# A change to a kernel

A Trainium2 kernel in raw Bass. Each change is traced through the code before it is run; then its result is given, and at the end why.

## The inputs

From the reference program:

~~~python
D_MODEL = 1024
BATCH = 1
SEQ = 256
DEPTH = 2
DEC_BATCH = 1
DEC_SEQ = 256
PAST_LEN = 128
N_EVEN = (DEPTH + 1) // 2
N_ODD = DEPTH // 2
ALPHA = (2.0 * DEPTH) ** 0.25
BETA = (8.0 * DEPTH) ** -0.25
LN_EPS = 1e-5
D_FF = 2816
CONV_W = 4
CONV_PAD_LEFT = 2
ML_WIDTH = D_MODEL
ML_HEADS = 4
ML_DH = ML_WIDTH // ML_HEADS
ML_QKV_BLOCK = 4
ML_NBLK = ML_WIDTH // ML_QKV_BLOCK
ML_CHUNK = 128
LRU_WIDTH = D_MODEL
LRU_BLOCKS = 16
LRU_BDIM = LRU_WIDTH // LRU_BLOCKS
LRU_C = 8.0
HG_HEADS = 8
HG_DH = 128
HG_WIDTH = HG_HEADS * HG_DH
HG_CHUNK = 16
RET_HEADS = 4
RET_DK = 256
RET_DV = 256
RET_QK_WIDTH = RET_HEADS * RET_DK
RET_WIDTH = RET_HEADS * RET_DV
RET_CHUNK = 128
ROPE_BASE = 10000.0
EVEN_SIZES = [ML_WIDTH, ML_WIDTH, LRU_WIDTH, LRU_WIDTH]
ODD_SIZES = [HG_WIDTH] * 5 + [RET_QK_WIDTH, RET_QK_WIDTH, RET_WIDTH, RET_WIDTH]
EVEN_IN = sum(EVEN_SIZES)
ODD_IN = sum(ODD_SIZES)
kernel_name = 'hybrid_bidir_mlstm_rglru_hgrn2_retnet_encoder'
~~~

The reference program's inputs, by name, type and shape:

~~~text
x_prompt: float32 [1, 256, 1024]
x_sample: float32 [1, 256, 1024]
ffn_a_w_in: float32 [2, 1024, 5632]
ffn_a_w_out: float32 [2, 2816, 1024]
ffn_b_w_in: float32 [2, 1024, 5632]
ffn_b_w_out: float32 [2, 2816, 1024]
ln_g: float32 [2, 3, 1024]
ln_b: float32 [2, 3, 1024]
ev_w_in: float32 [1, 1024, 4096]
ev_w_out: float32 [1, 2048, 1024]
ml_conv_w: float32 [1, 4, 1024]
ml_conv_b: float32 [1, 1024]
ml_wq: float32 [1, 256, 4, 4]
ml_wk: float32 [1, 256, 4, 4]
ml_wv: float32 [1, 256, 4, 4]
ml_w_ig: float32 [1, 2, 3072, 4]
ml_b_ig: float32 [1, 2, 4]
ml_w_fg: float32 [1, 2, 3072, 4]
ml_b_fg: float32 [1, 2, 4]
ml_norm_g: float32 [1, 1024]
lru_conv_w: float32 [1, 4, 1024]
lru_conv_b: float32 [1, 1024]
lru_w_a: float32 [1, 2, 16, 64, 64]
lru_b_a: float32 [1, 2, 1024]
lru_w_x: float32 [1, 2, 16, 64, 64]
lru_b_x: float32 [1, 2, 1024]
lru_lambda: float32 [1, 2, 1024]
od_w_in: float32 [1, 1024, 9216]
od_w_out: float32 [1, 2048, 1024]
hg_lb_logits: float32 [2, 1024]
hg_norm_g: float32 [1, 1024]
ret_norm_g: float32 [1, 1024]
~~~

## The kernel

This version passes the check below. Parts that the changes do not touch are left out, as marked.

~~~python
from contextlib import ExitStack
import concourse.bass as bass
import numpy as np
from concourse import mybir
F32 = mybir.dt.float32
F32R = mybir.dt.float32r
U8 = mybir.dt.uint8
ALU = mybir.AluOpType
ACT = mybir.ActivationFunctionType
P = 128
SEQS, L = 2, 256
T = SEQS * L
SB = L // P
NB = SEQS * SB
D = 1024
KD = D // P
# ... lines 17 to 24 left out
NH = 4
HT = 2
HG = 8
# ... lines 28 to 30 left out
SUB_POOL = (4, 5, 6, 7)
LOW_DVE = (4, 7)
# ... lines 33 to 38 stand in the diff
                  ("lb", 2 * KD), ("hg_g", KD), ("ret_g", KD)):
    VEC[_name] = sum(n for _, n in VEC.values()), _n
# ... lines 41 to 47 left out
def build(nc, a):
    off = [(nc.sbuf_base + 63) // 64 * 64]
    def at(name, shape, dt, where):
        return nc.alloc_sbuf_tensor_at(name, shape, dt, offset=where)
# ... lines 52 to 56 left out
    def sb(name, shape, dt=F32, area=off):
        t = at("sb_" + name, shape, dt, area[0])
        area[0] += size(shape, dt)
        assert area[0] <= nc.sbuf_usable_end, (name, area[0], nc.sbuf_usable_end)
        return t
    w4 = sb("w4", [P, 3, KD, 4])
# ... lines 63 to 70 left out
    con = sb("con", [P, NC - P])
    mean_r = sb("mean_r", [P, P], F32R)
# ... lines 73 to 79 stand in the diff
    gT = sb("gT", [P, 2, NB, NH])
    odd_area = [off[0]]
# ... lines 82 to 89 stand in the diff
    fa = [free]
    hh = sb("hh", [P, FT, T], F32R, fa)
    hl = sb("hl", [P, FT, T], F32R, fa)
    sg = sb("sg", [P, 2, T], F32, fa)
    hf = sb("hf", [P, 2, T], F32, fa)
    lt = at("sb_lt", [P, 4, T], F32, fa[0] - 4 * T * 4)
# ... lines 96 to 101 stand in the diff
    yB = ma[0]
    yhB = sb("yhB", [P, KD, T], F32R, ma)
    ylB = sb("ylB", [P, KD, T], F32R, ma)
    q_all = at("sb_q_all", [P, KD, T], F32, free)
    k_all = at("sb_k_all", [P, KD, T], F32, free + KD * T * 4)
    tmp = ma[0]
    va = [tmp]
    vT = sb("vT", [P, NB, D], F32, va)
    e0 = [ev_area[0] - 4 * T * 4]
    cc = sb("cc", [P, T], F32, e0)
    cv = sb("cv", [P, SEQS, L], F32, e0)
    gw = sb("gw", [P, 2, P], F32, e0)
    bd = sb("bd", [P, 3, P], F32, e0)
    assert e0[0] <= ev_area[0]
    e1 = [va[0]]
    gf = at("sb_gf", [NH, 2, T], F32, ev_area[0] - 2 * T * 4)
    th = sb("th", [P, 2, 2, T], F32, e1)
# ... lines 119 to 121 left out
    e2 = [e1[0]]
    lx = sb("lx", [P, SEQS, L], F32, e1)
# ... lines 124 to 130 stand in the diff
    rec = sb("rec", [P, 2, T], F32, e3)
    att = sb("att", [P, SEQS, SB, L], F32, e3)
# ... lines 133 to 138 left out
    gst = at("sb_gst", [P, KD, T], F32, yB + KD * T * 4)
    vst = at("sb_vst", [P, KD, NB, P], F32, yB)
# ... lines 141 to 145 left out
    KQ = sb("KQ", [P, 2, 2, T], F32, ha)
# ... lines 147 to 152 left out
    ks = sb("ks", [P, T], F32, ha)
# ... lines 154 to 181 left out
    with ExitStack() as ctx:
        ps = ctx.enter_context(nc.psum_tensor("ps", [P, 8, T], F32))
        def sem(name):
            return ctx.enter_context(nc.semaphore("s_" + name))
        const_in, odd_in, out_done = sem("const_in"), sem("odd_in"), sem("out_done")
        x_in = [[sem(f"x_in{q}_{k}") for k in range(0, KD, 2)] for q in range(SEQS)]
        raw_in, bd_in = [sem("raw_in0"), sem("raw_in1")], sem("bd_in")
        hi_done, lo_done, w_used = sem("hi_done"), sem("lo_done"), sem("w_used")
        prep_d, prep_a = sem("prep_d"), sem("prep_a")
        step_done = sem("step_done")
        y_done, mean_mm, sum_done, sq_done = sem("y_done"), sem("mean_mm"), sem("sum_done"), sem("sq_done")
        centre_in, mean_r_in = sem("centre_in"), sem("mean_r_in")
        var_mm, var_in, rstd_done = sem("var_mm"), sem("var_in"), sem("rstd_done")
        half_mm, y6_done, sq6_done = sem("half_mm"), sem("y6_done"), sem("sq6_done")
        msq_done, mean_ev, sub_done, sub_pool = sem("msq_done"), sem("mean_ev"), sem("sub_done"), sem("sub_pool")
        x_dve, x_act, xh_done, xl_pool, xl_dve = (sem(n) for n in ("x_dve", "x_act", "xh_done", "xl_pool", "xl_dve"))
        scaled = sem("scaled")
# ... lines 199 to 207 stand in the diff
            sem(n) for n in ("den_mm", "abs_done", "dmax_done", "att_done", "z_done"))
        pv_mm, hv_done, hsq_done = (sem(n) for n in ("pv_mm", "hv_done", "hsq_done"))
        hvar_mm, hvar_in, hrstd_done = sem("hvar_mm"), sem("hvar_in"), sem("hrstd_done")
        mix_done = sem("mix_done")
        lzero, lu_ev, lx_done, lg_mm, gelu_done, lt_done = (
            sem(n) for n in ("lzero", "lu_ev", "lx_done", "lg_mm", "gelu_done", "lt_done"))
        la_done, lw_done, lsq_done, lix_done = (
            sem(n) for n in ("la_done", "lw_done", "lsq_done", "lix_done"))
        a_sig, a_i, a_q, a_kq, a_g, a_vt_mm, a_vt = (
            sem(n) for n in ("a_sig", "a_i", "a_q", "a_kq", "a_g", "a_vt_mm", "a_vt"))
        a_diag_mm, a_diag, a_cp, a_lv_mm, a_up, a_pred = (
            sem(n) for n in ("a_diag_mm", "a_diag", "a_cp", "a_lv_mm", "a_up", "a_pred"))
        a_off_mm, a_off, a_pv, a_sq, a_var, a_vin, a_rstd = (
            sem(n) for n in ("a_off_mm", "a_off", "a_pv", "a_sq", "a_var", "a_vin", "a_rstd"))
        r_q, r_k, rv_ev, rg_ev, rvt_mm, rvt_ev, rqk_mm, ratt_done, rz_ev, rz_done = (
            sem(n) for n in ("r_q", "r_k", "rv_ev", "rg_ev", "rvt_mm", "rvt_ev", "rqk_mm", "ratt_done", "rz_ev",
                             "rz_done"))
        rsq_done = sem("rsq_done")
# ... lines 226 to 240 left out
        EV_F = (26, 27, 28, 29, 30, 33, 38, 39)
        EV_F_BANKS = (0, 1, 0, 1, 0, 1, 6, 0)
        LRU_BANKS, QKV_BANKS = (5, 3, 4, 7), (3, 4, 5)
# ... lines 244 to 322 left out
        def _(pool):
            pool.sem_inc(lo_done, 2)
            def lo(kt, sl):
                pool.wait_ge(hi_done, sl.n + 3)
                n = kt * P
                pool.tensor_tensor(wl[:, sl.par, 0:n], raw[:, sl.par, 0:n], wh[:, sl.par, 0:n].bitcast(F32),
                                   ALU.subtract).then_inc(lo_done, 1)
            def los(n, kt, n0, last, begun=False):
# ... lines 331 to 336 left out
                if last:
                    lo(last, Slot(n0, n // 2 - 1, 2, 2))
            def low_of_x(n, q, tiles):
                g = SEQS * n + q
                for k in tiles:
# ... lines 342 to 344 left out
                    pool.tensor_tensor(xl[:, k, part(q)], x[:, k, part(q)], xh[:, k, part(q)].bitcast(F32),
                                       ALU.subtract).then_inc(xl_pool, 1)
            def centre(ln):
                pool.wait_ge(mean_ev, ln + 1)
                pool.wait_ge(sq_done, KD * ln + KD - 1)
                for k in SUB_POOL:
                    pool.tensor_tensor(x[:, k, part(0)], x[:, k, part(0)], lt[:, 1, part(0)],
                                       ALU.subtract).then_inc(sub_pool, 1)
            for q in range(SEQS):
                lo(KD, Slot(0, 0, 2, q))
# ... lines 355 to 361 stand in the diff
                if kind == "ffn":
                    los(IN_SLOTS, KD, n0, KH, begun=True)
# ... lines 364 to 378 left out
        def _(pe):
            pe.sem_inc(w_used, 2)
            def proj_late(bank, kt, sl, rh, rl, between=()):
                pe.wait_ge(hi_done, sl.n + 3)
                out = ps[:, bank, :]
                for k in range(kt):
                    w_h = wh[:, sl.par, k * P:k * P + P]
                    pe.matmul(out, w_h, rh(k), start=k == 0, stop=False)
                    pe.matmul(out, w_h, rl(k), start=False, stop=False)
                    if k in between:
                        between[k]()
                pe.wait_ge(lo_done, sl.n + 3)
                for k in range(kt):
                    mm = pe.matmul(out, wl[:, sl.par, k * P:k * P + P], rh(k), start=False, stop=k == kt - 1)
                mm.then_inc(w_used, 1)
            def proj(bank, kt, sl, rh, rl, start=True, stop=True, ks=None):
                first, end = ks or (0, kt)
                if first == 0:
                    pe.wait_ge(hi_done, sl.n + 3)
                    pe.wait_ge(lo_done, sl.n + 3)
                out = ps[:, bank, :]
                for k in range(first, end):
                    w_h, w_l = (w[:, sl.par, k * P:k * P + P] for w in (wh, wl))
                    pe.matmul(out, w_h, rh(k), start=start and k == 0, stop=False)
                    pe.matmul(out, w_l, rh(k), start=False, stop=False)
                    mm = pe.matmul(out, w_h, rl(k), start=False, stop=stop and k == kt - 1)
                if end == kt:
                    mm.then_inc(w_used, 1)
# ... lines 407 to 414 left out
            def pair(banks, sls, n, rest=None):
# ... lines 416 to 461 left out
                for k in range(KD - 2, KD):
                    low_in(1, k)
                    mm = mul(0, 1, wh, xl, k, stop=k == KD - 1)
                mm.then_inc(w_used, 1)
                for k in range(KD):
                    mul(1, 1, wl, xh, k)
                    mm = mul(1, 1, wh, xl, k, stop=k == KD - 1)
# ... lines 469 to 480 left out
            def out_phase(ln, n0, kt, parts, second_half=None):
# ... lines 482 to 515 left out
                def half_of(b, q, first, end):
# ... lines 517 to 521 left out
                    for k in range(first, end):
# ... lines 523 to 526 left out
                        mm = pe.matmul(out, w_h, y_l, start=False, stop=k == kt - 1)
                    return mm
                def late_half(kh, between):
# ... lines 530 to 537 left out
                    for k in range(kt):
                        if k == kt - 4:
                            between()
                        mm = pe.matmul(out, wl[:, sl.par, k * P:k * P + P], rh(False)(k)[:, part(0)], start=False,
                                       stop=k == kt - 1)
                    return mm
                def half(q, kh, first, end):
                    sl, (rh, rl) = Slot(n0, last, 2 * per, per + kh), parts[kh]
                    out = ps[:, 5 - q, part(q)]
                    for k in range(first, end):
# ... lines 548 to 551 left out
                        mm = pe.matmul(out, w_h, y_l, start=False, stop=kh == per - 1 and k == kt - 1)
# ... lines 553 to 609 left out
            def even(n0, st, rest):
                def sl(j):
                    return Slot(n0, 0, 2, j)
                def lru_gates(t):
                    pe.wait_ge(lx_done, t + 1)
                    pe.wait_ge(bd_in, 32 * (t + 1))
                    for g, bank in enumerate(LRU_BANKS):
                        if t >= 1:
                            if g < 3:
                                pe.wait_ge((vt_ev, q_ev, k_ev)[g], t)
                            else:
                                pe.wait_ge(lt_done, 4 * t)
                        pe.matmul(ps[:, bank, :], lbd[:, g, :], lx[:].rearrange("p s t -> p (s t)"),
                                  start=True, stop=True).then_inc(lg_mm, 1)
                def inner(t):
                    bq, bk, bv = QKV_BANKS
                    u = um[:, :, 2:2 + L]
# ... lines 627 to 638 stand in the diff
                                       start=True, stop=True)
                    mm.then_inc(vt_mm, 1)
# ... lines 641 to 661 left out
                def keys_queries(h):
                    for q in range(SEQS):
                        for sb_ in range(SB):
                            for z in range(HT):
                                o = q * L + sb_ * P
                                mm = pe.matmul(ps[:, 6 + q, sb_ * L:(sb_ + 1) * L], k_all[:, HT * h + z, o:o + P],
                                               q_all[:, HT * h + z, q * L:(q + 1) * L],
                                               start=z == 0, stop=z == HT - 1)
                    mm.then_inc(qk_mm, 1)
                pe.wait_ge(rows_a, 7)
# ... lines 672 to 674 left out
                pe.wait_ge(g_done, 1)
                for d in range(2):
                    for b in range(NB):
                        o = (d * NB + b) * NH
                        mm = pe.transpose(ps[:, 4, o:o + NH], gi[:, d, b * P:(b + 1) * P], ident[0:NH, 0:NH])
                mm.then_inc(gT_mm, 1)
                def early_out(f, ks=None):
                    def y_b(k):
# ... lines 683 to 705 stand in the diff
                    elif h == 1:
                        pe.wait_ge(part_in, 2)
# ... lines 708 to 714 left out
                    for d, E in enumerate((Ef, Eb)):
                        pe.wait_ge(s_done, 2 * h + d + 1)
                        for q in range(SEQS):
                            pe.matmul(ps[:, 2 + d, q * L:(q + 1) * L], cn("ones"), E[:, q, 0:L], start=True, stop=False)
                            o = q * L + (P if d == 0 else 0)
# ... lines 720 to 725 stand in the diff
                        early_out(4)
                    elif h == 2:
# ... lines 728 to 746 left out
                    for z in range(HT):
                        for q in range(SEQS):
                            for sb_ in range(SB):
                                o = (HT * h + z) * P
                                mm = pe.matmul(ps[:, 2 + z, q * L:(q + 1) * L], vT[:, q * SB + sb_, o:o + P],
                                               att[:, q, sb_, :], start=sb_ == 0, stop=sb_ == SB - 1)
                    mm.then_inc(pv_mm, 1)
# ... lines 754 to 765 left out
            def odd(n0, st, rest):
                def sl(j):
                    return Slot(n0, 0, 2, j)
# ... lines 769 to 772 left out
                def turn_i(h):
                    pe.wait_ge(a_i, h + 1)
                    for b_ in range(NB):
                        mm = pe.transpose(ps[:, 3, b_ * P:(b_ + 1) * P], hi_[:, b_ * P:(b_ + 1) * P], ident)
# ... lines 777 to 781 left out
                def mix(h):
                    last = h == HG - 1
# ... lines 784 to 789 left out
                    def turn_v():
                        pe.wait_ge(rv_ev, h + 1)
                        for b_ in range(NB):
                            mm = pe.transpose(ps[:, 4, b_ * P:(b_ + 1) * P], rv[:, b_ * P:(b_ + 1) * P], ident)
# ... lines 794 to 801 left out
                    for b_ in range(NB):
                        c = slice(b_ * P, (b_ + 1) * P)
                        mm = pe.matmul(ps[:, 5, c], ks[:, c], hq[:, c], start=True, stop=True)
                    mm.then_inc(a_diag_mm, 1)
                    for l in range(LEVELS):
# ... lines 807 to 813 left out
                        for b_ in range(NB):
                            c = slice(b_ * P, (b_ + 1) * P)
                            mm = pe.matmul(ps[:, 6 - l % 2, c], KQ[:, l % 2, 0, c], KQ[:, l % 2, 1, c],
# ... lines 817 to 879 left out
                def scores(r, bank):
                    for q in range(SEQS):
                        for sb_ in range(SB):
                            for z in range(HT):
                                o = q * L + sb_ * P
                                mm = pe.matmul(ps[:, bank + q, sb_ * L:(sb_ + 1) * L], rk[:, r % 2, z, o:o + P],
                                               rq[:, r % 2, z, q * L:(q + 1) * L], start=z == 0, stop=z == HT - 1)
                    mm.then_inc(rqk_mm, 1)
                def values(r, bank):
                    pe.wait_ge(ratt_done, r + 1)
                    for z in range(HT):
                        for q in range(SEQS):
                            for sb_ in range(SB):
                                mm = pe.matmul(ps[:, bank + z, q * L:(q + 1) * L], vst[:, HT * r + z, q * SB + sb_, :],
# ... lines 894 to 940 left out
            for st, (kind, n0, fi) in enumerate(stages):
                if kind == "ffn":
                    ffn_in(fi, n0, st, rest)
                    if st == 0:
                        pe.wait_ge(const_in, 16 * 8)
                        pe.wait_ge(mean_r_in, 1)
# ... lines 947 to 951 left out
                else:
# ... lines 953 to 955 left out
                    def y(fresh):
                        def tile(k):
                            if fresh and k in (0, KD - HT):
                                pe.wait_ge(mix_done, mixed - (k == 0))
# ... lines 960 to 970 left out
        def _(act):
            def split(kt, sl):
                act.wait_ge(raw_in[sl.par], 16 * (sl.half + 1))
                act.wait_ge(w_used, sl.n + 1)
                act.activation(wh[:, sl.par, 0:kt * P], raw[:, sl.par, 0:kt * P], ACT.Copy).then_inc(hi_done, 1)
            def ln_and_exp():
                act.preload_act_table_set("natural_log_exp_and_others")
            def used(sl):
                act.wait_ge(w_used, sl.n + 3)
# ... lines 980 to 986 stand in the diff
                act.activation(sp[:, 1, :], sp[:, 1, :], ACT.Exp, scale=-1.0).then_inc(prep_a, 1)
                act.wait_ge(prep_a, 2)
                act.activation(sp[:, 1, :], sp[:, 1, :], ACT.Ln, bias=1.0).then_inc(prep_a, 1)
                act.wait_ge(prep_d, 1)
                act.activation(lb[:, 0:2, :], lb[:, 0:2, :], ACT.Exp).then_inc(prep_a, 1)
            def ffn(fi, n0, nxt, ln):
                def tile(i, b, after, begun=False):
                    if not begun:
                        split(KD, Slot(n0, i, 4, 2 * b + 1))
                    split(after, Slot(n0, i, 4, 2 * b + 2))
# ... lines 997 to 1009 left out
            def out_splits(n0, kt, ln, n=OUT_SLOTS, begun=1):
                for j in range(begun, 5):
                    split(kt, Slot(n0, 0, 2, j))
                    if j == n // KD + 1:
                        act.wait_ge(y_done, YN * ln + 3)
                        act.activation(xh[:, 0, :], x[:, 0, :], ACT.Copy).then_inc(centre_in, 1)
# ... lines 1016 to 1019 left out
            def layer_norm(ln, kind):
# ... lines 1021 to 1024 left out
                def last(q):
# ... lines 1026 to 1078 left out
            def even(n0):
                def sl(j):
                    return Slot(n0, 0, 2, j)
# ... lines 1082 to 1088 left out
                def decay_root(t):
                    act.wait_ge(lw_done, 2 * t + 2)
                    act.activation(th[:, 0, :, :], th[:, 0, :, :], ACT.Sqrt, scale=0.25).then_inc(lsq_done, 1)
                def gelu(t):
                    used(sl(ev_g(t)))
                    if t >= 1:
                        act.wait_ge(mix_done, t)
                    act.activation(lgl[:], ps[:, 2, :], ACT.Gelu_apprx_tanh).then_inc(gelu_done, 1)
                def decay(t):
                    act.wait_ge(lt_done, 4 * t + 2)
                    for d in range(2):
                        act.activation(la[:, d, :], th[:, 0, d, :], ACT.Exp,
                                       scale=sp[:, 1, d * KD + t:d * KD + t + 1],
                                       bias=sp[:, 1, d * KD + t:d * KD + t + 1]).then_inc(la_done, 1)
                    act.wait_ge(la_done, 2 * t + 2)
                    for d in range(2):
                        act.activation(th[:, 0, d, :], th[:, 0, d, :], ACT.Tanh,
                                       scale=sp[:, 2, d * KD + t:d * KD + t + 1],
                                       bias=sp[:, 2, d * KD + t:d * KD + t + 1]).then_inc(lw_done, 1)
                def lru_in(t):
# ... lines 1109 to 1113 left out
                    act.activation(lum[:, :, 2:2 + L], seqs(ps[:, 1, :]), ACT.Copy).then_inc(lu_ev, 1)
                lru_in(0)
                for t in range(KD):
                    last = t == KD - 1
                    if t == 0:
                        split(KD, sl(2))
# ... lines 1120 to 1122 left out
                    else:
                        act.wait_ge(vt_mm, t)
# ... lines 1125 to 1141 stand in the diff
                    if not last:
                        split(KD, sl(ev_u(t + 1) + 2))
                    decay(t)
                    decay_root(t)
                    if not last:
                        gelu(t)
                        if t >= 1:
                            split(KD, sl(ev_g(t) + 2))
                        inner_out(t)
                    else:
# ... lines 1152 to 1157 stand in the diff
                    act.activation(gf[:, d, :], ps[y:y + NH, 6, :], ACT.Identity, bias=gb[y:y + NH, 0:1]).then_inc(rows_a, 1)
                act.wait_ge(rows_a, 2)
                act.activation(g1[:], gf[:], ACT.Abs).then_inc(rows_a, 1)
                act.wait_ge(rows_a, 3)
                act.activation(g1[:], g1[:], ACT.Exp, scale=-1.0).then_inc(rows_a, 1)
                act.wait_ge(rows_a, 4)
                act.activation(g2[:], g1[:], ACT.Ln, bias=1.0).then_inc(rows_a, 1)
                for d in range(2):
# ... lines 1166 to 1192 stand in the diff
                        act.wait_ge(den_mm, 2 * h + d + 1)
                        act.activation(rec[:, d, :], ps[:, 2 + d, :], ACT.Abs).then_inc(abs_done, 1)
                    split(KD, sl(slots[h][0] + 2))
                    split(KD, sl(slots[h][1] + 2))
                    if h >= 1:
                        head_rstd(h - 1, rs[:])
                    if h >= 2:
                        act.wait_ge(mix_done, KD + h - 1)
                        gate(h, 0)
                        gate(h, 1)
                    split(KD, sl(slots[h][2] + 2))
# ... lines 1204 to 1207 left out
                    act.activation(k_all[:, HT * h:HT * h + HT, :], ps[:, 2:4, :], ACT.Copy).then_inc(hv_done, 1)
# ... lines 1209 to 1214 left out
            def odd(n0):
                def sl(j):
                    return Slot(n0, 0, 2, j)
                def ahead(j):
                    split(KD, sl(j + 2))
                def value(h):
# ... lines 1221 to 1223 left out
                    act.activation(hi_[:], ps[:, 3, :], ACT.Copy).then_inc(a_i, 1)
# ... lines 1225 to 1341 left out
        def _(dve):
            steps = [0]
            def step(ins, n=None):
                steps[0] += 1
                ins.then_inc(step_done, 1)
                dve.wait_ge(step_done, steps[0] + loop[0])
# ... lines 1348 to 1546 left out
            def even(n0):
# ... lines 1548 to 1563 left out
                def recurrent_out(t):
# ... lines 1565 to 1568 left out
                    dve.tensor_tensor(ylB[:, t, :], ix[:, 0, :], yhB[:, t, :].bitcast(F32),
                                      ALU.subtract).then_inc(mix_done, 1)
                def lru_conv(t):
                    dve.wait_ge(lu_ev, t + 1)
                    if t >= 1:
                        dve.wait_ge(lg_mm, 4 * t)
                    conv(lum, lx, "lru_cw", "lru_cb", t).then_inc(lx_done, 1)
                def value_centre(h):
                    v = vT[:, :, HT * h * P:HT * (h + 1) * P]
                    dve.wait_ge(vt_ev, HT * h + HT)
                    step(dve.tensor_reduce(vmean[:], v, mybir.AxisListType.X, ALU.add))
# ... lines 1580 to 1586 stand in the diff
                        dve.tensor_tensor(bd[:, j, :].rearrange("p (b d) -> p b d", d=4),
                                          w4[:, j, t, None, :].to_broadcast([P, 32, 4]),
                                          cn("bd")[:, :, None].to_broadcast([P, 32, 4]), ALU.mult)
                    dve.tensor_copy(gw[:].rearrange("p c (y n) -> p c y n", y=4)[:, :, :, 0:NH],
                                    wf[:, :, t, :, :]).then_inc(bd_done, 1)
                    if t >= 1:
# ... lines 1593 to 1598 stand in the diff
                    dve.scalar_tensor_tensor(ix, ix, 1.0, x_, ALU.add, ALU.mult).then_inc(lix_done, 1)
                    if t >= 2 and t % 2 == 0:
                        value_centre(t // 2 - 1)
                    dve.wait_ge(lix_done, t + 1)
                    if t < KD - 1:
# ... lines 1604 to 1611 stand in the diff
                    for q in range(SEQS):
                        for d in range(2):
                            def way(t_):
                                return t_ if d == 0 else t_[:, ::-1]
                            c = slice(q * L, (q + 1) * L)
                            ins = dve.tensor_tensor_scan(way(dst[:, d, c]), d0(d, c, way), way(d1(d, c)), 0.0, op0, op1)
                    return ins
                ones = cn("ones")[0:NH, 0:1].to_broadcast([NH, L])
                step(scan(g2, lambda d, c, way: ones, lambda d, c: gf[:, d, c], ALU.mult, ALU.add))
# ... lines 1621 to 1630 stand in the diff
                    dve.scalar_tensor_tensor(x[:, f, :], x[:, f, :], ALPHA, ps[:, EV_F_BANKS[f], :], ALU.mult,
                                             ALU.add).then_inc(part_in, 1)
                for h in range(NH):
                    for d, E in enumerate((Ef, Eb)):
                        dve.wait_ge(mb_mm, 2 * h + d + 1)
                        for q in range(SEQS):
                            own_, other = (0, 1) if d == 0 else (1, 0)
                            full, part = gT[:, d, q * SB + own_, h:h + 1], gT[:, d, q * SB + other, h:h + 1]
# ... lines 1639 to 1641 left out
                            m = 0 if d == 0 else L + P
                            ins = dve.scalar_tensor_tensor(E[:, q, L:L + P], ps[:, 2 + d, o:o + P], part,
# ... lines 1644 to 1649 stand in the diff
                    dve.wait_ge(qk_mm, h + 1)
                    for d, E in enumerate((Ef, Eb)):
                        dve.wait_ge(e_done, 2 * h + d + 1)
                        o1, o2 = (0, L + P) if d == 0 else (L, 0)
# ... lines 1654 to 1663 stand in the diff
                        r = seqs(rec[:, d, :])
                        if d == 0:
# ... lines 1666 to 1687 left out
            def odd(n0):
# ... lines 1689 to 1786 left out
                def ret(r):
                    c, more = NH + r, r < NH - 1
                    dve.wait_ge(rqk_mm, r + 1)
                    for st in range(SB):
                        o = 2 * L + 3 * P * r + P * (1 - st)
                        at = 4 if r == 0 else 6
# ... lines 1793 to 1830 left out
def _host_constants():
    s, t = np.arange(P)[:, None], np.arange(P)[None, :]
    con = np.zeros((P, NC), np.float32)
# ... lines 1834 to 1841 left out
    tri = np.zeros((P, 2 * L), np.float32)
    tri[:, 0:P][s > t] = -1e30
    tri[:, L + P:][s < t] = -1e30
    put("tri", tri)
    put("bd", np.arange(P)[:, None] // 4 == np.arange(32)[None, :])
# ... lines 1847 to 1855 stand in the diff
    decay = np.zeros((NH, P, 3 * P))
    for h in range(NH):
        def both(diff):
            fwd = np.where(diff >= 0, np.exp(np.minimum(diff * lg[h], 0.0)), 0.0)
            bwd = np.where(diff <= 0, np.exp(np.minimum(-diff * lg[NH - 1 - h], 0.0)), 0.0)
            return (fwd + bwd) / np.sqrt(HT * P)
        decay[h] = np.concatenate([both((t - s) * 1.0 - P), both((t - s) * 1.0), both((t - s) * 1.0 + P)], 1)
    odc = np.concatenate([np.cos(ang), np.sin(ang), decay.transpose(1, 0, 2).reshape(P, -1)], 1).astype(np.float32)
    return con, pmask, sel, odc
def _layout(v):
    def cols(w):
        return np.asarray(w).reshape(-1, P).T
# ... lines 1868 to 1871 left out
    v = {k: np.asarray(w) for k, w in v.items()}
    x_in = np.concatenate([v["x_prompt"][0], v["x_sample"][0]], 0).T.reshape(KD, P, T)
# ... lines 1874 to 1893 left out
    f, at = odo[0::2], 5 + 7 * HG - 1
    od = np.concatenate([od[:at]] + [w for r in range(NH) for w in (od[at + 4 * r:at + 4 * r + 4], f[2 * r:2 * r + 2])])
    every = list(range(KD))
    con, pmask, sel, odc = _host_constants()
    vec = np.concatenate([cols(v[n]) for n in (
        "ln_g", "ln_b", "ml_conv_w", "ml_conv_b", "ml_norm_g", "lru_conv_w", "lru_conv_b", "lru_b_a", "lru_b_x",
        "lru_lambda", "hg_lb_logits", "hg_norm_g", "ret_norm_g")], 1)
    w4 = np.stack([v[n].reshape(KD, P, 4) for n in ("ml_wq", "ml_wk", "ml_wv")]).transpose(2, 0, 1, 3)
    wg = np.stack([v["ml_w_ig"][0, 0], v["ml_w_fg"][0, 0], v["ml_w_ig"][0, 1], v["ml_w_fg"][0, 1]], 1)
    wg = wg.reshape(3, KD, 32, 1, 4, 4 * NH).repeat(4, 3).reshape(3, KD, P, 4, 4 * NH).transpose(2, 0, 1, 4, 3)
    gb = np.zeros((P, 1), np.float32)
# ... lines 1905 to 1928 left out
~~~

## The check

Each version is built for the chip and then run in the instruction-level simulator with its race detector on. The run must end, and the outputs must be finite and agree with the reference within bounds. A version can fail by a data race, a semaphore race, a deadlock, NaN or inf, wrong values, a read of memory that it has not written, or a refusal by the build. The simulator fills memory that was never written with NaN and refuses most reads of bytes that still belong to an earlier tile.

## Change 1, to the kernel above

~~~diff
--- before.py
+++ after.py
@@ -33,6 +33,7 @@
 LOW_POOL = tuple(k for k in range(KD) if k not in LOW_DVE)
 YN = KD + 1
 PAD = 3
+LOW = 32
 VEC = {}
 for _name, _n in (("ln_g", 6 * KD), ("ln_b", 6 * KD), ("ml_cw", 4 * KD), ("ml_cb", KD), ("ml_g", KD),
                   ("lru_cw", 4 * KD), ("lru_cb", KD), ("b_a", 2 * KD), ("b_x", 2 * KD), ("lam", 2 * KD),
@@ -73,7 +74,7 @@
     vec = sb("vec", [P, NV])
     pmask = sb("pmask", [P, LEVELS, P], U8)
     gb = sb("gb", [P, 1])
-    sel = sb("sel", [NH, NH, P])
+    sel = sb("sel", [LOW + NH, NH, P], F32R)
     sp = sb("sp", [P, 3, 2 * KD])
     hbias = sb("hbias", [P, 4 * KD])
     lb = sb("lb", [P, 3, KD])
@@ -82,8 +83,8 @@
     odc = sb("odc", [P, NO], F32, odd_area)
     vmean = sb("vmean", [P, NB], F32, odd_area)
     ev_area = [off[0]]
-    negM = sb("negM", [NH, 2, T], F32, ev_area)
-    thr = sb("thr", [NH, 2, T], F32, ev_area)
+    negM = sb("negM", [LOW + NH, 2, T], F32R, ev_area)
+    thr = sb("thr", [LOW + NH, 2, T], F32R, ev_area)
     mask_f = at("sb_mask_f", [P, LEVELS, P], F32, off[0])
     mean_f = at("sb_mean_f", [P, P], F32, off[0] + LEVELS * P * 4)
     free = (max(odd_area[0], ev_area[0]) + 511) // 512 * 512
@@ -96,6 +97,7 @@
     wgs = sb("wgs", [P, 3, KD, 4 * NH, 4], F32, fa)
     wgp = sb("wgp", [P, KD, 4 * NH, 4], F32, fa)
     wgr = sb("wgr", [P, 2, KD, 4 * NH], F32, fa)
+    sel_f = sb("sel_f", [LOW + NH, NH, P], F32, fa)
     ma = [free]
     yhA = sb("yhA", [P, KD, T], F32R, ma)
     ylA = sb("ylA", [P, KD, T], F32R, ma)
@@ -124,7 +126,8 @@
     lum = sb("lum", [P, SEQS, L + PAD + 1], F32, e1)
     lbd = sb("lbd", [P, 4, P], F32, e1)
     um = sb("um", [P, SEQS, L + PAD + 1], F32, e1)
-    gi = sb("gi", [NH, 2, T], F32, e2)
+    gi = at("sb_gi", [NH, 2, T], F32, e2[0] - 256)
+    e2[0] += 4 * 2 * T
     g1 = sb("g1", [NH, 2, T], F32, e2)
     g2 = sb("g2", [NH, 2, T], F32, e2)
     e3 = [va[0]]
@@ -199,9 +202,9 @@
         silu_done, glu_done, h_done = sem("silu_done"), sem("glu_done"), sem("h_done")
         um_zero, u_ev, c_lin, c_done, bd_done = sem("um_zero"), sem("u_ev"), sem("c_lin"), sem("c_done"), sem("bd_done")
         q_mm, k_mm, q_ev, k_ev = (sem(n) for n in ("q_mm", "k_mm", "q_ev", "k_ev"))
-        vt_mm, vt_ev = sem("vt_mm"), sem("vt_ev")
-        rows_a, g_done, marg_done, thr_done, gT_mm, gT_ev = (
-            sem(n) for n in ("rows_a", "g_done", "marg_done", "thr_done", "gT_mm", "gT_ev"))
+        vt_mm, vt_ev, gates_mm = sem("vt_mm"), sem("vt_ev"), sem("gates_mm")
+        rows_a, g_done, negM_done, marg_done, thr_done, thr_zero, thr_hi, thr_lo, thr_mm, gT_mm, gT_ev = (
+            sem(n) for n in ("rows_a", "g_done", "negM_done", "marg_done", "thr_done", "thr_zero", "thr_hi", "thr_lo", "thr_mm", "gT_mm", "gT_ev"))
         mb_mm, part_in, qk_mm, t_done, e_done, s_done = (
             sem(n) for n in ("mb_mm", "part_in", "qk_mm", "t_done", "e_done", "s_done"))
         den_mm, abs_done, dmax_done, att_done, z_done = (
@@ -355,7 +358,7 @@
                 low_of_x(0, q, LOW_POOL)
             pool.dma_start(con[:], a["con"][:, 0:NC - P]).then_inc(const_in, 16)
             pool.dma_start(mean_f[:], a["con"][:, NC - P:NC]).then_inc(const_in, 16)
-            for t, name in ((vec, "vec"), (mask_f, "pmask"), (w4, "w4"), (wgs, "wgs"), (gb, "gb"), (sel, "sel")):
+            for t, name in ((vec, "vec"), (mask_f, "pmask"), (w4, "w4"), (wgs, "wgs"), (gb, "gb"), (sel_f, "sel")):
                 pool.dma_start(t[:], a[name]).then_inc(const_in, 16)
             for st, (kind, n0, fi) in enumerate(stages):
                 more = st < len(stages) - 1
@@ -627,12 +630,17 @@
                     pe.wait_ge(bd_done, t + 1)
                     pe.wait_ge(c_done, t + 1)
                     pe.wait_ge(u_ev, t + 1)
+                    def gate_rows():
+                        pe.matmul(ps[:, 6, :], gw[:, 0, :], cc[:], start=t == 0, stop=False)
+                        return pe.matmul(ps[:, 6, :], gw[:, 1, :], u, start=False, stop=t == KD - 1)
+                    if t == KD - 1:
+                        gate_rows().then_inc(gates_mm, 1)
                     pe.wait_ge(lt_done, 4 * t + 2)
                     pe.matmul(ps[:, bq, :], bd[:, 0, :], cc[:], start=True, stop=True).then_inc(q_mm, 1)
                     pe.wait_ge(lt_done, 4 * t + 3)
                     pe.matmul(ps[:, bk, :], bd[:, 1, :], cc[:], start=True, stop=True).then_inc(k_mm, 1)
-                    pe.matmul(ps[:, 6, :], gw[:, 0, :], cc[:], start=t == 0, stop=False)
-                    pe.matmul(ps[:, 6, :], gw[:, 1, :], u, start=False, stop=t == KD - 1)
+                    if t < KD - 1:
+                        gate_rows()
                     for b in range(NB):
                         o = 2 + (b % SB) * P
                         mm = pe.matmul(ps[:, bv, b * P:(b + 1) * P], um[:, b // SB, o:o + P], bd[:, 2, :],
@@ -683,23 +691,26 @@
                         if f == 0 and k in (0, KD - 1):
                             pe.wait_ge(mix_done, KD - (k == 0))
                         return yhB[:, k, :]
-                    proj(EV_F_BANKS[f], KD, sl(EV_F[f]), y_b, lambda k: ylB[:, k, :], ks=ks)
+                    if f == 0:
+                        proj_late(EV_F_BANKS[f], KD, sl(EV_F[f]), y_b, lambda k: ylB[:, k, :])
+                    else:
+                        proj(EV_F_BANKS[f], KD, sl(EV_F[f]), y_b, lambda k: ylB[:, k, :], ks=ks)
                 pe.wait_ge(vt_ev, KD)
                 for h in range(NH):
                     if h >= 1:
                         pe.wait_ge(hv_done, h)
                     else:
-                        pe.wait_ge(marg_done, 1)
+                        pe.wait_ge(negM_done, 2)
                         pe.wait_ge(gelu_done, KD)
                     for d in range(2):
                         pe.matmul(ps[:, 2 + d, :], sel[:, h, :], negM[:, d, :], start=True, stop=True).then_inc(mb_mm, 1)
+                    def margin():
+                        for d in range(2):
+                            mm = pe.matmul(ps[:, 4 + d, :], sel[:, h, :], thr[:, d, :], start=True, stop=True)
+                        mm.then_inc(thr_mm, 1)
                     if h >= 1:
                         pe.wait_ge(dmax_done, 2 * h)
-                    else:
-                        pe.wait_ge(thr_done, 1)
-                        pe.wait_ge(gT_ev, 1)
-                    for d in range(2):
-                        pe.matmul(ps[:, 4 + d, :], sel[:, h, :], thr[:, d, :], start=True, stop=True)
+                        margin()
                     if h == 0:
                         pe.wait_ge(z_done, 2)
                         early_out(0)
@@ -720,6 +731,9 @@
                             mm = pe.matmul(ps[:, 2 + d, o:o + P], cn("ones"), E[:, q, L:L + P], start=False, stop=True)
                         mm.then_inc(den_mm, 1)
                     if h == 0:
+                        pe.wait_ge(thr_lo, 1)
+                        pe.wait_ge(gT_ev, 1)
+                        margin()
                         early_out(1)
                     elif h == 1:
                         pe.wait_ge(part_in, 3)
@@ -980,7 +994,8 @@
             def constants():
                 act.wait_ge(const_in, 16 * 8)
                 act.activation(mean_r[:], mean_f[:], ACT.Copy).then_inc(mean_r_in, 1)
-                act.wait_ge(mean_r_in, 1)
+                act.activation(sel[:], sel_f[:], ACT.Copy).then_inc(mean_r_in, 1)
+                act.wait_ge(mean_r_in, 2)
                 lam = vc("lam", 0, 2 * KD)
                 act.activation(sp[:, 1, :], lam, ACT.Abs).then_inc(prep_a, 1)
                 act.wait_ge(prep_a, 1)
@@ -1125,17 +1140,22 @@
                         act.wait_ge(c_lin, t)
                     act.activation(um[:, :, 2:2 + L], seqs(ps[:, 0, :]), ACT.Copy).then_inc(u_ev, 1)
                     split(KD, sl(ev_m(t) + 2))
-                    if t >= 1:
-                        act.wait_ge(mix_done, t)
-                    for g in range(2):
-                        for d in range(2):
-                            act.wait_ge(lg_mm, 4 * t + 2 * g + d + 1)
-                            act.activation(th[:, g, d, :], ps[:, LRU_BANKS[2 * g + d], :], ACT.Tanh, scale=0.5,
-                                           bias=hbias[:, (2 * g + d) * KD + t:(2 * g + d) * KD + t + 1]).then_inc(lt_done, 1)
+                    def lru_tanh():
+                        if t >= 1:
+                            act.wait_ge(mix_done, t)
+                        for g in range(2):
+                            for d in range(2):
+                                act.wait_ge(lg_mm, 4 * t + 2 * g + d + 1)
+                                act.activation(th[:, g, d, :], ps[:, LRU_BANKS[2 * g + d], :], ACT.Tanh, scale=0.5,
+                                               bias=hbias[:, (2 * g + d) * KD + t:(2 * g + d) * KD + t + 1]).then_inc(lt_done, 1)
+                    if not last:
+                        lru_tanh()
                     if 1 <= t < KD - 1:
                         lru_in(t + 1)
                     act.wait_ge(c_lin, t + 1)
                     act.activation(seqs(cc[:]), cv[:], ACT.Silu, bias=vc("ml_cb", t)).then_inc(c_done, 1)
+                    if last:
+                        lru_tanh()
                     if t == 0:
                         lru_in(1)
                         split(KD, sl(4))
@@ -1152,6 +1172,7 @@
                         split(KD, sl(ev_g(t) + 2))
                 ln_and_exp()
                 act.wait_ge(lix_done, KD)
+                act.wait_ge(gates_mm, 1)
                 act.wait_ge(vt_mm, KD)
                 for d in range(2):
                     y = 32 * (2 * d + 1)
@@ -1166,27 +1187,32 @@
                     y = 64 * d
                     act.activation(gi[:, d, :], ps[y:y + NH, 6, :], ACT.Identity, bias=gb[y:y + NH, 0:1]).then_inc(rows_a, 1)
                 inner_out(KD - 1)
-                split(KD, sl(EV_F[0]))
                 gelu(KD - 1)
-                split(KD, sl(EV_F[1]))
-                act.wait_ge(gT_mm, 1)
-                act.activation(gT[:].rearrange("p d b h -> p (d b h)"), ps[:, 4, 0:2 * NB * NH],
-                               ACT.Copy).then_inc(gT_ev, 1)
-                act.wait_ge(marg_done, 1)
-                act.activation(thr[:], g1[:], ACT.Exp).then_inc(thr_done, 1)
                 def gate(h, z):
                     used(sl(EV_Z[h, z]))
                     bank = 1 if (h, z) == (1, 0) else 0 if (h, z) == (1, 1) else z
                     act.activation(zs[h % 2][:, z, :], ps[:, bank, :], ACT.Sigmoid).then_inc(z_done, 1)
-                act.wait_ge(thr_done, 1)
+                act.wait_ge(rows_a, 7)
                 gate(0, 0)
                 gate(0, 1)
+                act.wait_ge(gT_mm, 1)
+                act.activation(gT[:].rearrange("p d b h -> p (d b h)"), ps[:, 4, 0:2 * NB * NH],
+                               ACT.Copy).then_inc(gT_ev, 1)
                 ln_and_exp()
+                act.wait_ge(marg_done, 1)
+                split(KD, sl(EV_F[0]))
                 slots = {0: (26, 27, 28), 1: (29, 30, 31, 32), 2: (33, 34, 35), 3: (36, 37, 38)}
                 for h in range(NH):
                     for d, E in enumerate((Ef, Eb)):
                         act.wait_ge(t_done, 2 * h + d + 1)
                         act.activation(E[:], E[:], ACT.Exp).then_inc(e_done, 1)
+                    if h == 0:
+                        act.wait_ge(marg_done, 2)
+                        act.activation(g2[:], g2[:], ACT.Exp).then_inc(thr_done, 1)
+                        act.wait_ge(thr_done, 1)
+                        act.wait_ge(thr_zero, 1)
+                        act.activation(thr[0:NH, :, :], g2[:], ACT.Copy).then_inc(thr_hi, 1)
+                        split(KD, sl(EV_F[1]))
                     if h >= 1:
                         act.wait_ge(att_done, h)
                     for d in range(2):
@@ -1580,7 +1606,7 @@
                     step(dve.tensor_scalar(vmean[:], vmean[:], 1.0 / (HT * P), None, ALU.mult))
                     step(dve.tensor_tensor(v, v, vmean[:, :, None].to_broadcast([P, NB, HT * P]), ALU.subtract))
                 lru_conv(0)
-                for t in range(KD):
+                def inner_conv(t):
                     if t >= 1:
                         dve.wait_ge(vt_mm, t)
                     for j in range(3):
@@ -1593,6 +1619,9 @@
                         dve.wait_ge(c_done, t)
                     dve.wait_ge(u_ev, t + 1)
                     conv(um, cv, "ml_cw", None, t).then_inc(c_lin, 1)
+                for t in range(KD):
+                    if t < KD - 1:
+                        inner_conv(t)
                     dve.wait_ge(lt_done, 4 * t + 4)
                     dve.wait_ge(lx_done, t + 1)
                     x_ = lx[:].rearrange("p s t -> p (s t)")[:, None, :].to_broadcast([P, 2, T])
@@ -1604,8 +1633,12 @@
                         lru_conv(t + 1)
                     scaled_input(t)
                     scans(t)
+                    if t == KD - 2:
+                        inner_conv(t + 1)
                     if t < KD - 1:
                         recurrent_out(t)
+                dve.wait_ge(vt_mm, KD)
+                step(dve.memset(negM[:].bitcast(F32), 0.0))
                 dve.wait_ge(rows_a, 5)
                 step(dve.scalar_tensor_tensor(gf[:], gf[:], 0.0, g2[:], ALU.min, ALU.subtract))
                 def scan(dst, d0, d1, op0, op1):
@@ -1621,10 +1654,12 @@
                 dve.wait_ge(rows_a, 7)
                 dve.tensor_tensor(gi[:], gi[:], g2[:], ALU.subtract).then_inc(g_done, 1)
                 dve.wait_ge(g_done, 1)
-                step(scan(g1, lambda d, c, way: way(gi[:, d, c]), lambda d, c: gi[:, d, c], ALU.max, ALU.max))
-                step(dve.tensor_scalar(negM[:], g1[:], -1.0, None, ALU.mult))
-                step(dve.tensor_tensor(g1[:], negM[:], g2[:], ALU.subtract))
-                dve.tensor_scalar(g1[:], g1[:], 88.0, None, ALU.min).then_inc(marg_done, 1)
+                step(scan(gf, lambda d, c, way: way(gi[:, d, c]), lambda d, c: gi[:, d, c], ALU.max, ALU.max))
+                m_hi, m_lo = negM[0:NH, :, :], negM[LOW:LOW + NH, :, :]
+                dve.tensor_scalar(m_hi, gf[:], -1.0, None, ALU.mult).then_inc(negM_done, 1)
+                dve.wait_ge(negM_done, 1)
+                dve.scalar_tensor_tensor(m_lo, gf[:], -1.0, m_hi.bitcast(F32), ALU.mult, ALU.subtract).then_inc(negM_done, 1)
+                dve.scalar_tensor_tensor(g2[:], gf[:], -1.0, g2[:], ALU.mult, ALU.subtract).then_inc(marg_done, 1)
                 dve.wait_ge(gT_ev, 1)
                 def early_out(f):
                     dve.wait_ge(w_used, Slot(n0, 0, 2, EV_F[f]).n + 3)
@@ -1644,6 +1679,9 @@
                                                            tri[:, m:m + P], ALU.add, ALU.min)
                         ins.then_inc(t_done, 1)
                     if h == 0:
+                        dve.wait_ge(marg_done, 1)
+                        dve.tensor_scalar(g2[:], g2[:], 88.0, None, ALU.min).then_inc(marg_done, 1)
+                        dve.memset(thr[:].bitcast(F32), 0.0).then_inc(thr_zero, 1)
                         recurrent_out(KD - 1)
                     else:
                         square_sum(h - 1, q_all[:, HT * (h - 1):HT * h, :])
@@ -1654,10 +1692,15 @@
                         dve.tensor_tensor(E[:, :, 0:L], E[:, :, 0:L], ps[:, 6:8, o1:o1 + L], ALU.mult)
                         dve.tensor_tensor(E[:, :, L:L + P], E[:, :, L:L + P], ps[:, 6:8, o2:o2 + P],
                                           ALU.mult).then_inc(s_done, 1)
+                    if h == 0:
+                        dve.wait_ge(thr_hi, 1)
+                        dve.tensor_tensor(thr[LOW:LOW + NH, :, :], g2[:], thr[0:NH, :, :].bitcast(F32),
+                                          ALU.subtract).then_inc(thr_lo, 1)
                     if h < NH - 1:
                         early_out((0, 3, 5)[h])
                     for d, E in enumerate((Ef, Eb)):
                         dve.wait_ge(abs_done, 2 * h + d + 1)
+                        dve.wait_ge(thr_mm, h + 1)
                         dve.tensor_tensor(rec[:, d, :], rec[:, d, :], ps[:, 4 + d, :], ALU.max).then_inc(dmax_done, 1)
                         dve.wait_ge(dmax_done, 2 * h + d + 1)
                         step(dve.reciprocal(rec[:, d, :], rec[:, d, :]))
@@ -1847,9 +1890,9 @@
     pmask = np.zeros((P, LEVELS, P), np.float32)
     for l in range(LEVELS):
         pmask[:, l, :] = (s >> (l + 1) == t >> (l + 1)) & (s >> l != t >> l)
-    sel = np.zeros((NH, NH, P), np.float32)
+    sel = np.zeros((LOW + NH, NH, P), np.float32)
     for h in range(NH):
-        sel[h, h, :] = 1.0
+        sel[h, h, :] = sel[LOW + h, h, :] = 1.0
     half = HT * P // 2
     ang = np.arange(L, dtype=np.float64)[None, :] * 10000.0 ** (-np.arange(half, dtype=np.float64)[:, None] / half)
     lg = np.log(1.0 - 2.0 ** (-5.0 - np.arange(NH, dtype=np.float64)))
~~~

### Trace

1. The diff, hunk by hunk.
   - `LOW = 32` is a new constant.
   - `sel` becomes F32R, [36, NH, P].
   - `negM` and `thr` become F32R, [36, 2, T].
   - `sel_f` (2048 B) is added after `wgr`.
   - `gi` moves from `sb(..., e2)` to `e2[0] - 256`, and `e2[0]` still advances 4096 B.
   - New semaphores: `gates_mm`, `negM_done`, `thr_zero`, `thr_hi`, `thr_lo`, `thr_mm`.
   - The pool DMA for sel now targets `sel_f`.
   - PE: the gate rows of t=7 move ahead. `early_out(0)` uses `proj_late`. The margin matmuls (banks 4, 5) of head 0 move behind its denominators.
   - ACT: it copies `sel`, reorders the tanh of t=7, waits on `gates_mm`, and moves the splits of slots 26 and 27, the `gT` copy and the `thr` exp.
   - DVE: `inner_conv(7)` runs before `recurrent_out(6)`. `negM` and `thr` are memset and split high/low. The running max goes to `gf` and the margin to `g2`. `rec` max waits on `thr_mm`.
   - Host: `sel` rows 32..35 repeat rows 0..3.

2. sel. The DMA fills all 36 rows of `sel_f`, and the host array is zero outside rows 0..3 and 32..35. ACT waits `const_in` 128, copies to `sel`, then waits `mean_r_in` 2. Every later ACT increment, such as the `rows_a` that PE waits on, therefore follows the copy. PE's wait for `mean_r_in` 1 is met by the `mean_r` copy, the first of two increments on ACT's strict FIFO. Closed.

3. Bytes of negM and thr. `ev_area` holds `negM` (4096 B) and then `thr` (4096 B). `e0` starts 8192 B below its end, so cc and cv lie on negM, and gw (1024 B) and bd (1536 B) lie on thr. `gf` sits at the end minus 4096, exactly on thr. Does the negM memset hit live cc or cv? DVE waits `vt_mm` 8. PE issues that after the last q, k and gate matmuls and after waiting `c_done` 8, which is ACT's last read of cv. Closed. Does the thr memset hit live gf? The last readers of gf are m_lo and the g2 operation, and DVE waits `marg_done` 1 on the later of these before the memset. ACT writes `thr[0:NH]` only after `thr_zero` 1. Closed.

4. High and low parts. m_hi = round(-gf) on partitions 0..3, then `dve.wait_ge(negM_done, 1)`, then m_lo = -gf - m_hi onto partitions 32..35. Both inputs start in quadrant 0, so the unequal-quadrant hazard of the Trainium skill's VectorE page does not arise. PE waits `negM_done` 2. Rows 4..31 are zero in both operands. The margin -gf - g2 equals the former negM - g2. The memsets write through an F32 view, and the Trainium skill does not say whether that is refused as an F32R matmul source.

5. Head 0, can the engines block? ACT does gates, `gT`, waits `marg_done` 1, splits slot 26. PE's `mb_mm` needs `negM_done` 2 and `gelu_done` 8. DVE then gives `t_done` 1 and 2, `marg_done` 2, `thr_zero` and `recurrent_out(7)`. PE's `proj_late` on slot 26 waits `mix_done` 8 at k=7, which DVE reaches without that projection. ACT does Exp of E, then thr_done, `thr_hi`, and the split of 27. DVE produces s_done, then `thr_lo` from g2 and `thr_hi`. PE issues denominators, waits `thr_lo` 1, and margin raises `thr_mm` to 1. DVE's rec max waits that. For h=1..3 margin adds one each, meeting h+1. No cycle in the printed lines.

6. The last t=7 trip. PE waits `c_done` 8 before the gate rows. ACT does Silu before its tanh now, and that needs `c_lin` 8 from `inner_conv(7)`, which DVE runs after `scans(6)`. That conv needs `vt_mm` 7 and `u_ev` 8, neither of which depends on the tanh of t=7. The tanh then waits `mix_done` 7, from `recurrent_out(6)`. Closed. The vt matmuls stay after the q and k matmuls.

7. gi. Sizes: `e2 = [e1[0]]` is taken after th and lines 119-121, and lx starts at that same byte. Call it B. lx is B..B+2048 and lum follows. Formerly gi was B..B+4096. Now gi is B-256..B+3840, while g1 remains at B+4096. The first 256 B of gi, i.e. gi[:, 0, 0:64] on partitions 0..3, fall just below B, perhaps in the tail of whatever was allocated last there. What lives there? th is 8192 B (`[P, 2, 2, T]`). Lines 119-121 are left out, but printed uses of the recurrent branch need la and lgl, which no printed line allocates; they plausibly stand there.

8. Which order protects those bytes? ACT's waits before its gi write are `lix_done` 8, `gates_mm` 1, `vt_mm` 8 and its own rows. `lix_done` 8 is raised by the DVE operation that reads lx, so it releases lx and what DVE used before, but nothing that DVE does after it. DVE's `scaled_input(7)` and `scans(7)` come after it, and `recurrent_out(7)` comes much later, inside head 0. If the tail is th or la, ACT's gi write is unordered with those DVE accesses: DVE waits `rows_a` only after the scans, and ACT waits on nothing the scans raise.

9. If the tail is lgl: ACT writes gi, then `gelu(KD - 1)` writes lgl[:] over all 128 partitions. It waits its projection slot and `mix_done` 7, both of which can precede DVE's reading of gi. DVE reads gi under `rows_a` 7 for the subtract and writes it back, then scans it, and PE transposes it under `g_done` 1. Nothing orders gelu with any of these. Again two unordered accesses to the same bytes. The overlap stays open for each plausible neighbour.

10. Remaining places. PSUM bank 4: the margin of head 0 waits `gT_ev` 1, so the gT transposes have been evacuated. `early_out(0)` writes bank 0 after `z_done` 2. g2: ACT's in-place Exp waits `marg_done` 2, and DVE's later read waits `thr_hi` 1. Both close.

11. Weighing: the margin and split machinery is consistently synchronised. The new placement of gi drops 256 B onto state of the recurrent branch, which is live into head 0, while ACT's waits do not cover what DVE does after `lix_done` 8. The forecast is a reported data race between ACT's write near gi and DVE's (or PE's) use of those bytes; wrong values would be the consequence without the detector. The left-out neighbour keeps some doubt, as does the F32 memset.

Verdict before the run: it fails with a data race (chance of passing: 10 in 100).

### Result

The version passed the check. It also gave the right result on a Trainium2 chip.

## Why change 1 passed

A near version failed with a data race:

~~~text
PsumBankConflict: PSUM bank conflict (core 0): DVE READ(ps) and the earlier PE WRITE(ps) both use PSUM bank 4, partitions 0-31, and nothing orders them: the earlier instruction is PE instruction #2526 and engine DVE is only synchronized with PE instructions through #2521.
Prior Instruction I-3140 :  PE Matmult wait:S[s_gT_ev]>=1 out=[dt.float32@ps_set+2048:[[4096, 128], [1, 512]]] in=[dt.float32r@sb_thr_70_set:[[1024, 36], [1, 512]], dt.float32r@sb_sel_62_set:[[512, 36], [1, 128]]] start_tensor_calc=True stop_tensor_calc=True tile_size=(64, 128) tile_position=(0, 0) 
[cut]
~~~

From that version to this one:

~~~diff
--- before.py
+++ after.py
@@ -204,6 +204,6 @@
         q_mm, k_mm, q_ev, k_ev = (sem(n) for n in ("q_mm", "k_mm", "q_ev", "k_ev"))
         vt_mm, vt_ev, gates_mm = sem("vt_mm"), sem("vt_ev"), sem("gates_mm")
-        rows_a, g_done, negM_done, marg_done, thr_done, thr_zero, thr_hi, thr_lo, gT_mm, gT_ev = (
-            sem(n) for n in ("rows_a", "g_done", "negM_done", "marg_done", "thr_done", "thr_zero", "thr_hi", "thr_lo", "gT_mm", "gT_ev"))
+        rows_a, g_done, negM_done, marg_done, thr_done, thr_zero, thr_hi, thr_lo, thr_mm, gT_mm, gT_ev = (
+            sem(n) for n in ("rows_a", "g_done", "negM_done", "marg_done", "thr_done", "thr_zero", "thr_hi", "thr_lo", "thr_mm", "gT_mm", "gT_ev"))
         mb_mm, part_in, qk_mm, t_done, e_done, s_done = (
             sem(n) for n in ("mb_mm", "part_in", "qk_mm", "t_done", "e_done", "s_done"))
@@ -707,5 +707,6 @@
                     def margin():
                         for d in range(2):
-                            pe.matmul(ps[:, 4 + d, :], sel[:, h, :], thr[:, d, :], start=True, stop=True)
+                            mm = pe.matmul(ps[:, 4 + d, :], sel[:, h, :], thr[:, d, :], start=True, stop=True)
+                        mm.then_inc(thr_mm, 1)
                     if h >= 1:
                         pe.wait_ge(dmax_done, 2 * h)
@@ -1700,4 +1701,5 @@
                     for d, E in enumerate((Ef, Eb)):
                         dve.wait_ge(abs_done, 2 * h + d + 1)
+                        dve.wait_ge(thr_mm, h + 1)
                         dve.tensor_tensor(rec[:, d, :], rec[:, d, :], ps[:, 4 + d, :], ALU.max).then_inc(dmax_done, 1)
                         dve.wait_ge(dmax_done, 2 * h + d + 1)
~~~

The riskiest place is head 0's margin in PSUM banks 4 and 5. The removed code issued those matmuls before the denominators, so DVE's `dve.wait_ge(abs_done, 2 * h + d + 1)` covered them: ACT raises `abs_done` after `den_mm`, and MATMULs complete in program order (Trainium skill, TensorE page). Now `margin()` for head 0 follows `mm.then_inc(den_mm, 1)`, so `abs_done` says nothing about it. Heads 1 to 3 still issue `margin()` first.

`mm.then_inc(thr_mm, 1)` on the second matmul and `dve.wait_ge(thr_mm, h + 1)` restore the order; one increment per head gives 1, 2, 3, 4.

The near version lacked exactly these lines. Its message names a DVE read of bank 4 against PE #2526, with `wait:S[s_gT_ev]>=1` and 36-row `sb_thr` and `sb_sel` operands: head 0's d = 0 margin matmul. DVE was synchronized only through #2521, likely the last denominator matmul of d = 0, seen through `den_mm` and `abs_done`. The DVE instruction is cut; it is likely the `ps[:, 4 + d, :]` read in the `ALU.max`.

The rule is in the message and in the PSUM page: two engines on one bank and quadrant need an order.

The owner of the 256 bytes under the moved `gi` is not printed; the passing run reported no race there.

The trace in hindsight. Steps 7 to 9 went wrong. Step 7 says `la` and `lgl` "plausibly stand there", a guess at left-out lines, and step 9 turns it into "two unordered accesses" for "each plausible neighbour". The code prints only `gi = at("sb_gi", [NH, 2, T], F32, e2[0] - 256)`, not whose bytes these are or whether they are live. That was an open doubt, not a race, and the run reported none. Step 11 then states as fact that the 256 bytes fall on live state of the recurrent branch and bases the failing verdict on it.

Step 5 reached the deciding line but tested it only for deadlock: "DVE's rec max waits that." It never asked why `abs_done` no longer suffices. The printed order, `mm.then_inc(den_mm, 1)` and then `margin()` for head 0, shows it. Step 10 checked bank 4 only against the earlier `gT` evacuation, not against DVE's later read.

The counts in steps 3 and 5 hold: `negM` and `thr` are 4096 bytes each, and `thr_mm` reaches h + 1.

To carry over. When a matmul moves behind the instruction whose semaphore used to cover it, check that the reader of its bank gets a wait that counts the moved matmul. An overlap with a buffer whose allocation is not printed stays a doubt and does not carry a forecast.
